# Tensor-engine filler matmuls and reordered split and table work between the routing tail and the first expert block

A Trainium2 kernel in raw Bass, reviewed for correctness before it was run.

## The reference

~~~python
import jax, jax.numpy as jnp
from jax import lax
import numpy as np
D_MODEL = 1024
BATCH = 1
SEQ = 512
DEPTH = 1
DEC_BATCH = 1
DEC_SEQ = 1024
PAST_LEN = 128
D_MIX = D_MODEL
A_WIDTH = D_MIX // 2
B_WIDTH = D_MIX - A_WIDTH
CHUNK = 128
A_HEADS = 4
A_HEAD_DIM = A_WIDTH // A_HEADS
POOL_WINDOWS = (2, 4, 8, 16)
B_GROUPS = len(POOL_WINDOWS)
B_GROUP_DIM = B_WIDTH // B_GROUPS
N_GROUPS = 4
EXPERTS_PER_GROUP = 8
N_EXPERTS = N_GROUPS * EXPERTS_PER_GROUP
TOP_K = 2
D_EXPERT = D_MODEL // 2
ROW_BLOCK = 128
N_MOD = 6
LN_EPS = 1e-5
ALPHA = (2.0 * DEPTH) ** 0.25
BETA = (8.0 * DEPTH) ** -0.25
kernel_name = "hybrid_sgu_pool_hmoe_encoder"
def layer_norm(x, g, b):
    xf = x.astype(jnp.float32)
    mu = jnp.mean(xf, axis=-1, keepdims=True)
    xc = xf - mu
    var = jnp.mean(xc * xc, axis=-1, keepdims=True)
    return (xc * lax.rsqrt(var + LN_EPS) * g + b).astype(x.dtype)
def multiscale_pool(p):
    bsz, s, _ = p.shape
    pg = p.reshape(bsz, s, B_GROUPS, B_GROUP_DIM).astype(jnp.float32)
    cs = jnp.concatenate([jnp.zeros((bsz, 1, B_GROUPS, B_GROUP_DIM), jnp.float32),
                          jnp.cumsum(pg, axis=1)], axis=1)
    t = jnp.arange(s)
    outs = []
    for g, w in enumerate(POOL_WINDOWS):
        lo = jnp.clip(t - w // 2, 0, s)
        hi = jnp.clip(t + w // 2, 0, s)
        win_sum = cs[:, hi, g] - cs[:, lo, g]
        cnt = (hi - lo).astype(jnp.float32)[None, :, None]
        outs.append(win_sum / cnt - pg[:, :, g])
    return jnp.stack(outs, axis=2).astype(p.dtype)
def token_mixer(h, w_in, v_norm_g, v_norm_b, w_spatial, b_spatial, w_pool, pool_scale, w_out):
    bsz, s, _ = h.shape
    z = h @ w_in
    za = jax.nn.gelu(z[..., :2 * A_WIDTH])
    u = za[..., :A_WIDTH]
    v = layer_norm(za[..., A_WIDTH:], v_norm_g, v_norm_b)
    v = v.reshape(bsz, s // CHUNK, CHUNK, A_HEADS, A_HEAD_DIM)
    v = jnp.einsum('hqp,bnphc->bnqhc', w_spatial, v) + b_spatial.T[:, :, None]
    a_out = u * v.reshape(bsz, s, A_WIDTH)
    pooled = multiscale_pool(z[..., 2 * A_WIDTH:])
    b_out = jnp.einsum('bsgc,gcd->bsgd', pooled, w_pool).reshape(bsz, s, B_WIDTH) * pool_scale
    return jnp.concatenate([a_out, b_out], axis=-1) @ w_out
def grouped_experts(h, e_id, e_w, w_gate_up, w_down):
    t_tok, d = h.shape
    tk = t_tok * TOP_K
    flat_e = e_id.reshape(-1)
    flat_w = e_w.reshape(-1)
    order = jnp.argsort(flat_e)
    sorted_e = flat_e[order]
    sorted_tok = (order // TOP_K).astype(jnp.int32)
    sorted_w = flat_w[order].astype(h.dtype)
    counts = jnp.bincount(flat_e, length=N_EXPERTS)
    padded = (counts + ROW_BLOCK - 1) // ROW_BLOCK * ROW_BLOCK
    seg_start = jnp.cumsum(counts) - counts
    pad_end = jnp.cumsum(padded)
    pad_start = pad_end - padded
    dest = pad_start[sorted_e] + jnp.arange(tk) - seg_start[sorted_e]
    n_blocks = -(-(tk + N_EXPERTS * (ROW_BLOCK - 1)) // ROW_BLOCK)
    rows = n_blocks * ROW_BLOCK
    buf_tok = jnp.full((rows,), t_tok, jnp.int32).at[dest].set(sorted_tok)
    buf_w = jnp.zeros((rows,), h.dtype).at[dest].set(sorted_w)
    block_e = jnp.minimum(jnp.searchsorted(pad_end, jnp.arange(n_blocks) * ROW_BLOCK, side='right'),
                          N_EXPERTS - 1)
    h_pad = jnp.concatenate([h, jnp.zeros((1, d), h.dtype)], axis=0)
    def block_fn(args):
        tok, w, e = args
        xb = h_pad[tok]
        gu = xb @ w_gate_up[e]
        y = (jax.nn.silu(gu[:, :D_EXPERT]) * gu[:, D_EXPERT:]) @ w_down[e]
        return y * w[:, None]
    yb = lax.map(block_fn, (buf_tok.reshape(n_blocks, ROW_BLOCK),
                            buf_w.reshape(n_blocks, ROW_BLOCK), block_e))
    out = jnp.zeros((t_tok + 1, d), h.dtype).at[buf_tok].add(yb.reshape(rows, d))
    return out[:t_tok]
def hierarchical_moe(h, w_route_group, b_route_group, w_route_expert, b_route_expert, w_gate_up, w_down):
    t_tok = h.shape[0]
    g_logits = (h @ w_route_group).astype(jnp.float32) + b_route_group
    g_prob = jax.nn.softmax(g_logits, axis=-1)
    g_idx = jnp.argmax(g_logits, axis=-1)
    g_w = jnp.take_along_axis(g_prob, g_idx[:, None], axis=-1)[:, 0]
    e_logits = (h @ w_route_expert).astype(jnp.float32).reshape(t_tok, N_GROUPS, EXPERTS_PER_GROUP) + b_route_expert
    e_logits = jnp.take_along_axis(e_logits, g_idx[:, None, None], axis=1)[:, 0]
    top_v, top_j = lax.top_k(e_logits, TOP_K)
    e_w = jax.nn.softmax(top_v, axis=-1) * g_w[:, None]
    e_id = g_idx[:, None].astype(jnp.int32) * EXPERTS_PER_GROUP + top_j.astype(jnp.int32)
    return grouped_experts(h, e_id, e_w, w_gate_up, w_down)
def encoder_layer(x, c, w_ada, b_ada, w_in, v_norm_g, v_norm_b, w_spatial, b_spatial, w_pool, pool_scale,
                  w_out, ln1_g, ln1_b, w_route_group, b_route_group, w_route_expert, b_route_expert,
                  w_gate_up, w_down, ln2_g, ln2_b):
    bsz, s, d = x.shape
    mod = (jax.nn.silu(c) @ w_ada + b_ada).reshape(bsz, 1, N_MOD, d)
    sh1, sc1, g1, sh2, sc2, g2 = (mod[:, :, i] for i in range(N_MOD))
    h = x * (1 + sc1) + sh1
    mix = token_mixer(h, w_in, v_norm_g, v_norm_b, w_spatial, b_spatial, w_pool, pool_scale, w_out)
    x = layer_norm(ALPHA * x + g1 * mix, ln1_g, ln1_b)
    h = x * (1 + sc2) + sh2
    y = hierarchical_moe(h.reshape(bsz * s, d), w_route_group, b_route_group, w_route_expert,
                         b_route_expert, w_gate_up, w_down).reshape(bsz, s, d)
    return layer_norm(ALPHA * x + g2 * y, ln2_g, ln2_b)
def trunk(x, c, w_ada, b_ada, w_in, v_norm_g, v_norm_b, w_spatial, b_spatial, w_pool, pool_scale,
          w_out, ln1_g, ln1_b, w_route_group, b_route_group, w_route_expert, b_route_expert,
          w_gate_up, w_down, ln2_g, ln2_b):
    for l in range(DEPTH):
        x = encoder_layer(x, c, w_ada[l], b_ada[l], w_in[l], v_norm_g[l], v_norm_b[l], w_spatial[l],
                          b_spatial[l], w_pool[l], pool_scale[l], w_out[l], ln1_g[l], ln1_b[l],
                          w_route_group[l], b_route_group[l], w_route_expert[l], b_route_expert[l],
                          w_gate_up[l], w_down[l], ln2_g[l], ln2_b[l])
    return x
def setup_inputs(seed: int = 0) -> dict:
    key = jax.random.key(seed)
    ks = jax.random.split(key, 26)
    L = DEPTH
    def nrm(k, shape, s):
        return jax.random.normal(k, shape, jnp.float32) * s
    return {
        "x_prompt": nrm(ks[0], (BATCH, SEQ, D_MODEL), 1.0),
        "x_sample": nrm(ks[1], (DEC_BATCH, DEC_SEQ, D_MODEL), 1.0),
        "c_prompt": nrm(ks[2], (BATCH, D_MODEL), 1.0),
        "c_sample": nrm(ks[3], (DEC_BATCH, D_MODEL), 1.0),
        "w_ada": nrm(ks[4], (L, D_MODEL, N_MOD * D_MODEL), D_MODEL ** -0.5),
        "b_ada": nrm(ks[5], (L, N_MOD * D_MODEL), 0.02),
        "w_in": nrm(ks[6], (L, D_MODEL, 2 * A_WIDTH + B_WIDTH), D_MODEL ** -0.5),
        "v_norm_g": 1.0 + nrm(ks[7], (L, A_WIDTH), 0.02),
        "v_norm_b": nrm(ks[8], (L, A_WIDTH), 0.02),
        "w_spatial": nrm(ks[9], (L, A_HEADS, CHUNK, CHUNK), CHUNK ** -0.5),
        "b_spatial": 1.0 + nrm(ks[10], (L, A_HEADS, CHUNK), 0.1),
        "w_pool": nrm(ks[11], (L, B_GROUPS, B_GROUP_DIM, B_GROUP_DIM), B_GROUP_DIM ** -0.5),
        "pool_scale": 1.0 + nrm(ks[12], (L, B_WIDTH), 0.1),
        "w_out": nrm(ks[13], (L, D_MIX, D_MODEL), BETA * D_MIX ** -0.5),
        "ln1_g": 1.0 + nrm(ks[14], (L, D_MODEL), 0.02),
        "ln1_b": nrm(ks[15], (L, D_MODEL), 0.02),
        "w_route_group": nrm(ks[16], (L, D_MODEL, N_GROUPS), D_MODEL ** -0.5),
        "b_route_group": nrm(ks[17], (L, N_GROUPS), 0.01),
        "w_route_expert": nrm(ks[18], (L, D_MODEL, N_EXPERTS), D_MODEL ** -0.5),
        "b_route_expert": nrm(ks[19], (L, N_GROUPS, EXPERTS_PER_GROUP), 0.01),
        "w_gate_up": nrm(ks[20], (L, N_EXPERTS, D_MODEL, 2 * D_EXPERT), D_MODEL ** -0.5),
        "w_down": nrm(ks[21], (L, N_EXPERTS, D_EXPERT, D_MODEL), BETA * D_EXPERT ** -0.5),
        "ln2_g": 1.0 + nrm(ks[22], (L, D_MODEL), 0.02),
        "ln2_b": nrm(ks[23], (L, D_MODEL), 0.02),
    }
def reference(x_prompt, x_sample, c_prompt, c_sample, w_ada, b_ada, w_in, v_norm_g, v_norm_b, w_spatial,
              b_spatial, w_pool, pool_scale, w_out, ln1_g, ln1_b, w_route_group, b_route_group,
              w_route_expert, b_route_expert, w_gate_up, w_down, ln2_g, ln2_b):
    y_prompt = trunk(x_prompt, c_prompt, w_ada, b_ada, w_in, v_norm_g, v_norm_b, w_spatial, b_spatial,
                     w_pool, pool_scale, w_out, ln1_g, ln1_b, w_route_group, b_route_group,
                     w_route_expert, b_route_expert, w_gate_up, w_down, ln2_g, ln2_b)
    y_sample = trunk(x_sample, c_sample, w_ada, b_ada, w_in, v_norm_g, v_norm_b, w_spatial, b_spatial,
                     w_pool, pool_scale, w_out, ln1_g, ln1_b, w_route_group, b_route_group,
                     w_route_expert, b_route_expert, w_gate_up, w_down, ln2_g, ln2_b)
    return (y_prompt, y_sample)
_drawn_inputs = setup_inputs
def setup_inputs(seed=0):
    import zlib
    import numpy as np
    out = dict(_drawn_inputs(seed))
    spreads = {}
    factors = {'v_norm_g': 5.944,
     'v_norm_b': 8.0,
     'b_route_group': 20.694,
     'b_route_expert': 13.566,
     'ln2_g': 7.961,
     'ln2_b': 8.214,
     'b_spatial': 3.036,
     'pool_scale': 2.76}
    for name, (base, spread) in spreads.items():
        noise = np.random.default_rng([zlib.crc32(name.encode()), seed]).standard_normal(out[name].shape)
        drawn = base * np.exp(spread * noise) if base else spread * noise
        out[name] = __import__('jax').numpy.asarray(drawn.astype(out[name].dtype))
    for name, factor in factors.items():
        out[name] = (out[name] * factor).astype(out[name].dtype)
    return out
~~~

## The kernel before

This version passed the check below.

Parts that the change does not touch are left out, as marked.

~~~python
from contextlib import ExitStack
import concourse.bass as bass
from concourse import mybir
F32 = mybir.dt.float32
F32R = mybir.dt.float32r
I32 = mybir.dt.int32
ACT = mybir.ActivationFunctionType
ALU = mybir.AluOpType
AX = mybir.AxisListType
P = 128
D = 1024
KD = D // P
SEQS = (512, 1024)
T = sum(SEQS)
NT = T // P
SEQ_TILES = ((0, SEQS[0] // P), (SEQS[0] // P, NT))
AW = D // 2
HEADS = 4
WINDOWS = (2, 4, 8, 16)
NG = 4
EPG = 8
NE = NG * EPG
DE = D // 2
KE = DE // P
NMOD = 6
EPS = 1e-5
ALPHA = 2.0 ** 0.25
PAIRS = 2 * T
MAXBLK = (PAIRS + NE * P) // P
TAB = MAXBLK + 2
EBLK = T // P
COLS = NE * EBLK
NO_ROW = 4096.0
FAR = 1e30
F_SLOTS = 4
F_BANKS = 4
GU_SLOTS = 7
DN_SLOTS = 4
ADA_N = 256
CB = 2 * KD
NCOL = CB + HEADS + len(WINDOWS)
PT = 2 * P
NP = T // PT
FIRST_PAIRS, LAST_PAIRS = (0, 2), (1, 5)
EDGE = 8
HALO = 16
PW = HALO + PT + EDGE
ADA0_SLOTS = 3
WIN_SLOTS = 3
N_OPEN = 2
POINTS = ((0, "k6"), (0, "k7"),
# ... lines 52 to 54 left out
POINT_BANK = {"k6": 6, "k7": 7, "u1": 2, "u3": 3, "p1": 4, "p3": 5}
POINT_ORDER = ("k6", "k7", "u1", "u3", "p1", "p3")
N_LATE = len(POINTS)
# ... lines 58 to 75 left out
def encoder(nc, ins, outs):
    ctx = ExitStack()
    with ctx:
        names = []
        def sem(name):
            names.append(name)
            return ctx.enter_context(nc.semaphore(name))
# ... lines 83 to 95 left out
        KB = 1024
# ... lines 97 to 292 left out
        ps = [ctx.enter_context(nc.psum_tensor(f"bank{b}", [P, 512], F32)) for b in range(8)]
        mod_d = nc.dram_tensor("mod_rows", (2, NMOD * D), F32).ap()
        h2_d = nc.dram_tensor("h2_rows", (1 + T, D), F32).ap()
        x1_d = nc.dram_tensor("x1_rows", (T, D), F32).ap()
        y_d = nc.dram_tensor("y_rows", (PAIRS, D), F32).ap()
# ... lines 298 to 308 left out
        S = {n: sem(n) for n in (
# ... lines 310 to 352 left out
        def _(sp):
# ... lines 354 to 497 left out
            for n in range(DN_SLOTS):
                load_dn(n // 2, n % 2)
            sp.wait_ge(S["eid_ready"], 1)
            n_blocks = sp.value_load(block_n[0:1, 0:1], min_val=NE, max_val=MAXBLK)
            def expert_of(i):
                return sp.value_load(block_e[0:1, bass.ds(i, 1)], min_val=0, max_val=NE - 1)
            def refill(i, first=False):
                e, e_next = expert_of(i), expert_of(i + 1)
                with sp.If(e < e_next):
# ... lines 507 to 522 left out
            with sp.Fori(1, n_blocks) as i:
                refill(i)
            sp.wait_ge(S["gu_used"], 4 * n_blocks)
            sp.wait_ge(S["g2_added"], 16)
            sp.wait_ge(S["x1_stored"], 16 * NT)
# ... lines 528 to 530 left out
            for t in range(NT):
                sp.dma_start(fin[t][:], x1_d[bass.ds(t * P, P), :]).then_inc(x1_loaded[t // 4], 16)
            sp.wait_ge(S["y_scattered"], n_blocks * 16)
            for t in range(NT):
                s = t % F_SLOTS
# ... lines 536 to 540 left out
        def _(pool):
            st = Steps(pool, S["pool_steps"], S["pool_carrier"])
            st.done(pool.memset(ident[:], 0.0))
            st.sync()
            nc.gpsimd.affine_select(out=ident[:], in_=ident[:], compare_op=ALU.not_equal, fill=1.0, base=0,
                                    pattern=[[-1, P]], channel_multiplier=1).then_inc(S["ident_made"], 1)
            st.done(pool.memset(half_neg[:], -0.5))
            nc.gpsimd.iota(edge_i[:], pattern=[[1, EDGE]], base=0, channel_multiplier=0,
                           allow_small_or_imprecise_dtypes=True).then_inc(S["edge_iota"], 1)
            pool.wait_ge(S["ada_made"], KD + N_OPEN)
            pool.memset(sp_l[:], 1.0).then_inc(S["spl_ones"], 1)
# ... lines 552 to 566 left out
            def routing_consts():
# ... lines 568 to 574 left out
                for dst, pattern, at, step in ((iota_c[:], [[1, COLS]], 0, 0), (iota_p[:], [[0, 1]], 0, 1), (tiles128[:], [[P, EBLK]], 0, 0),
                                               (rev[:], [[-1, NE]], NE, 0), (first_row[:], [[T, NE]], 0, 0),
                                               (vals[:, 0, :], [[P, NT]], 1, 1), (vals[:, 1, :], [[-P, NT]], -1, -1)):
                    nc.gpsimd.iota(dst, pattern=pattern, base=at, channel_multiplier=step,
                                   allow_small_or_imprecise_dtypes=True).then_inc(S["rt_consts"], 1)
            pool.wait_ge(S["mod_init"], 32)
            add_rows(0, "k6")
# ... lines 582 to 601 left out
            def column(i):
                return pool.value_load(block_c[0:1, bass.ds(i, 1)], min_val=0, max_val=COLS - 1)
            def gather(i, first=False):
                if not first:
                    pool.wait_ge(S["gathered"], 16 * i)
                    pool.wait_ge(S["xgT_made"], i)
                nc.gpsimd.tensor_copy(g_idx[:], table_g[:, bass.ds(0 if first else column(i), 1)]).then_inc(S["idx_ready"], 1)
                pool.wait_ge(S["idx_ready"], i + 1)
                pool.sem_inc(S["pool_carrier"], 1)
                nc.gpsimd.indirect_dma_start(out=xg[:], out_offset=None, in_=h2_d,
                                             in_offset=bass.IndirectOffsetOnAxis(ap=g_idx[:, 0:1], axis=0)).then_inc(S["gathered"], 16)
            def scatter(i):
# ... lines 614 to 619 left out
                nc.gpsimd.indirect_dma_start(out=y_d, out_offset=bass.IndirectOffsetOnAxis(ap=s_idx[:, 0:1], axis=0),
                                             in_=y_sb[:], in_offset=None, bounds_check=PAIRS - 1,
                                             oob_is_err=False).then_inc(S["y_scattered"], 16)
            gather(0, first=True)
            pool.wait_ge(S["g2_row"], 2)
            nc.gpsimd.dma_start(mod_d[:, 5 * D:], g2_rows[:], accum_op=ALU.add).then_inc(S["g2_added"], 16)
            pool.wait_ge(S["eid_ready"], 1)
            n_blocks = pool.value_load(block_n[0:1, 0:1], min_val=NE, max_val=MAXBLK)
            last_block = pool.value_load(block_n[0:1, 1:2], min_val=NE - 1, max_val=MAXBLK - 1)
            gather(1)
            gather(2)
            gather(3)
            pool.wait_ge(S["tab_ready"], 2)
            scatter(0)
            with pool.Fori(2, n_blocks) as i:
                gather(i + 2)
                scatter(i - 1)
            scatter(last_block)
            pool.wait_ge(S["gathered"], 16 * (n_blocks + 2))
            pool.sem_inc(S["pool_carrier"], 1)
            for t in range(NT):
# ... lines 641 to 643 left out
        def _(act):
# ... lines 645 to 844 left out
            high_xT(0)
            act.wait_ge(S["eid_ready"], 1)
            act.wait_ge(S["g2_added"], 16)
            n_blocks = act.value_load(block_n[0:1, 0:1], min_val=NE, max_val=MAXBLK)
            last_block = act.value_load(block_n[0:1, 1:2], min_val=NE - 1, max_val=MAXBLK - 1)
            def expert_of(i):
                return act.value_load(block_e[0:1, bass.ds(i, 1)], min_val=0, max_val=NE - 1)
            def expert_block(i, first=False):
                e, e_next = expert_of(i), expert_of(i + 1)
                with act.If(e < e_next):
# ... lines 855 to 858 left out
                with act.If(e < e_next):
                    high_gu(e_next, 3)
                if first:
                    for c in range(2):
                        high_dn(0, c)
# ... lines 864 to 868 left out
                high_aT(i)
            expert_block(0, first=True)
            expert_block(1)
            with act.Fori(2, n_blocks) as i:
                expert_block(i)
            act.wait_ge(S["dn_used"], 2 * last_block)
            for t in range(NT):
                for c in range(2):
                    last = nc.scalar.activation(diag[:, c, t, :], ident[:], ACT.Copy, scale=wts[:, c, t:t + 1])
            last.then_inc(S["w_act"], 1)
            take_y(last_block)
            def f_store(t, lo=0, hi=D):
                q = 0 if t < SEQ_TILES[0][1] else 1
# ... lines 882 to 898 left out
        def _(dve):
# ... lines 900 to 917 left out
            dve.wait_ge(S["ident_made"], 1)
            nv.tensor_tensor(pair_sum[:], ident[0:4, 0:2], ident[0:4, 2:4], ALU.add).then_inc(S["c_low"], 1)
            dve.wait_ge(S["c_ready"], 2)
            nv.tensor_tensor(c_hl[:, :, 2:4], ps[6][:, 0:2 * KD].rearrange("p (s k) -> p k s", s=2),
# ... lines 922 to 938 left out
            def k_low(k):
                dve.wait_ge(S["k_high"], k + 1)
                nv.tensor_tensor(hT_l[0][:, k, :], h_raw[0][:, k, :], hT_h[0][:, k, :].bitcast(F32), ALU.subtract).then_inc(S["k_low"], 1)
            def next_pair(k, bank):
                return modulate_k(1, k, ps[bank][:, PT:2 * PT])
            low_ada0(0)
            dve.wait_ge(S["cols_ready"], 1)
# ... lines 946 to 1009 left out
            def pool_p(i):
# ... lines 1011 to 1015 left out
                for level in range(len(WINDOWS)):
# ... lines 1017 to 1019 left out
                    n -= 2 * b
                for e, here, first in ((0, i in FIRST_PAIRS, 0), (1, i in LAST_PAIRS, PT - EDGE)):
                    if here:
                        for g, w in enumerate(WINDOWS):
                            c = slice(first + HALO - w // 2, first + HALO - w // 2 + EDGE)
                            st.done(nv.tensor_tensor(abuf[:, g, c], abuf[:, g, c], edge_w[:, e, g, :], ALU.mult))
                        st.sync()
                        for g, w in enumerate(WINDOWS):
                            c = slice(first + HALO - w // 2, first + HALO - w // 2 + EDGE)
                            st.done(nv.tensor_tensor(abuf[:, g, c], abuf[:, g, c], pbuf[:, g, first + HALO:first + HALO + EDGE], ALU.subtract))
                for g, w in enumerate(WINDOWS):
                    c = slice(lo + HALO - w // 2, hi + HALO - w // 2)
# ... lines 1032 to 1039 left out
            def b_out(i):
# ... lines 1041 to 1047 left out
                last.then_inc(S["b_copied"], 1)
            def edge_out(i, bank, n):
                dve.wait_ge(S["fb_made"], n)
                nv.tensor_tensor(z2T[:, i, 4:8, PT - EDGE:PT], ps[bank][:, 0:4 * EDGE].rearrange("p (g m) -> p g m", g=4),
                                 cols[:, CB + HEADS:NCOL, None].to_broadcast([P, 4, EDGE]), ALU.mult).then_inc(S["fb_copied"], 1)
            def low_z(t, s, pair):
# ... lines 1054 to 1137 left out
            def select(j):
                a, b = 2 * j, 2 * j + 2
                G, E = logits[:, a:b, 0:NG], logits[:, a:b, NG:NG + NE]
# ... lines 1141 to 1223 left out
            st.done(nv.tensor_reduce(le_at[:], ended_at[:], AX.X, ALU.max))
            st.done(nv.tensor_copy(block_n[:, 0:1], ps[5][0:1, NE:NE + 1]))
            st.done(nv.tensor_scalar(block_n[:, 1:2], ps[5][0:1, NE:NE + 1], -1.0, None, ALU.add))
            step(nv.tensor_scalar(e_col[:, 0:1], le_n[:], float(NE - 1), None, ALU.min))
            step(nv.tensor_tensor(since[:], iota_p[0:TAB, :], le_at[:], ALU.subtract))
# ... lines 1229 to 1231 left out
            st.done(nv.tensor_tensor(g_a[:], logits[:, :, 0:NG], gmax[:, :, None].to_broadcast([P, NT, NG]), ALU.subtract))
            st.sync()
            nv.tensor_tensor(ex[:], v12[:, 1, :], v12[:, 0, :], ALU.subtract).then_inc(S["list_dve"], 1)
            dve.wait_ge(S["list_pe"], 3)
            st.done(nv.tensor_copy(block_e[:], ps[5][0:1, 0:TAB]))
            nv.tensor_copy(block_c[:], ps[5][0:1, TAB:2 * TAB]).then_inc(S["eid_ready"], 1)
            st.sync()
            def low_gu(e, c):
                dve.wait_ge(S["gu_split_h"], 4 * e + c + 1)
                nv.tensor_tensor(gu_slot(gu_l, e, c), gu_slot(gu_raw, e, c), gu_slot(gu_h, e, c).bitcast(F32), ALU.subtract).then_inc(S["gu_split_l"], 1)
            def low_dn(e, c):
                dve.wait_ge(S["dn_split_h"], 2 * e + c + 1)
                nv.tensor_tensor(dn_slot(dn_l, e, c), dn_slot(dn_raw, e, c), dn_slot(dn_h, e, c).bitcast(F32), ALU.subtract).then_inc(S["dn_split_l"], 1)
            def gate(i):
                dve.wait_ge(S["silu_made"], i + 1)
                if not (isinstance(i, int) and i == 0):
                    dve.wait_ge(S["aT_e_made"], i)
                nv.tensor_tensor(act_a[:], ps[1][:], act_s[:], ALU.mult).then_inc(S["act_ready"], 1)
            def low_aT(i):
                dve.wait_ge(S["aT_h_made"], i + 1)
                nv.tensor_tensor(aT_l[:], ps[4][:].rearrange("p (k m) -> p k m", k=KE), aT_h[:].bitcast(F32), ALU.subtract).then_inc(S["aT_l_made"], 1)
            def low_xT(i):
                dve.wait_ge(S["xT_h_made"], i + 1)
                for b in range(2):
                    last = nv.tensor_tensor(xT_l[:, 4 * b:4 * b + 4, :], ps[2 + b][:].rearrange("p (k m) -> p k m", k=4),
                                            xT_h[:, 4 * b:4 * b + 4, :].bitcast(F32), ALU.subtract)
                last.then_inc(S["xT_l_made"], 1)
            n_blocks = dve.value_load(block_n[0:1, 0:1], min_val=NE, max_val=MAXBLK)
            def expert_of(i):
                return dve.value_load(block_e[0:1, bass.ds(i, 1)], min_val=0, max_val=NE - 1)
            for c in range(3):
                low_gu(0, c)
            low_xT(0)
            low_gu(0, 3)
            def scatter_table():
                v = ps[7][:, 0:COLS]
                st.done(nv.tensor_tensor(tab_neg[:], v, tab_neg[:], ALU.max))
                step(nv.tensor_scalar(tab_u[:], v, 0.0, float(T), ALU.is_lt, ALU.mult))
                step(nv.tensor_tensor(tab_neg[:], tab_neg[:], tab_u[:], ALU.add))
                step(nv.tensor_scalar(tab_u[:], v, 0.0, NO_ROW, ALU.is_equal, ALU.mult))
                nv.scalar_tensor_tensor(table_s[:], tab_neg[:], -1.0, tab_u[:], ALU.add, ALU.add).then_inc(S["tab_ready"], 1)
            def weights():
                dve.wait_ge(S["w_act"], 1)
                st.done(nv.tensor_reduce(gw[:], g_a[:], AX.X, ALU.add))
                step(nv.tensor_scalar(den[:], ex[:], 1.0, None, ALU.add))
                step(nv.tensor_tensor(den[:], den[:], gw[:], ALU.mult))
                step(nv.reciprocal(wts[:, 0, :], den[:]))
                step(nv.tensor_tensor(wts[:, 1, :], wts[:, 0, :], ex[:], ALU.mult))
            def expert_block(i, first=False):
                e, e_next = expert_of(i), expert_of(i + 1)
                with dve.If(e < e_next):
                    for c in range(3):
                        low_gu(e_next, c)
                if first:
                    scatter_table()
                gate(i)
                low_xT(i + 1)
                with dve.If(e < e_next):
                    low_gu(e_next, 3)
                if first:
                    for c in range(2):
                        low_dn(0, c)
                    weights()
                else:
                    with dve.If(expert_of(i - 1) < e):
                        for c in range(2):
                            low_dn(e, c)
                low_aT(i)
            expert_block(0, first=True)
            with dve.Fori(1, n_blocks) as i:
                expert_block(i)
            dve.wait_ge(S["last_loaded"], 64)
            def f_residual(t):
                q, bank = 0 if t < SEQ_TILES[0][1] else 1, 2 * (t % F_BANKS)
                dve.wait_ge(S["y_summed"], t + 1)
                for b in range(2):
                    c = slice(512 * b, 512 * (b + 1))
                    last = nv.tensor_tensor(gated[:, c], ps[bank + b][:], g2b[q][:, c], ALU.mult)
                last.then_inc(S["f_gated"], 1)
                dve.wait_ge(S["f_gated"], t + 1)
                dve.wait_ge(x1_loaded[t // 4], 64)
                nv.scalar_tensor_tensor(fin[t][:], fin[t][:], ALPHA, gated[:], ALU.mult, ALU.add, accum_out=f_sum[:, t:t + 1]).then_inc(S["f_taken"], 1)
                dve.wait_ge(S["f_taken"], t + 1)
                nv.tensor_scalar(f_mean[:, t:t + 1], f_sum[:, t:t + 1], -1.0 / D, None, ALU.mult).then_inc(S["f_centre"], 1)
            def f_variance(t):
                dve.wait_ge(S["f_squared"], t + 1)
                nv.tensor_scalar(f_varr[:, t:t + 1], f_sqsum[:, t:t + 1], 1.0 / D, EPS, ALU.mult, ALU.add).then_inc(S["f_var"], 1)
            def f_gain(t):
                dve.wait_ge(S["f_centre"], t + 1)
                nv.scalar_tensor_tensor(fin[t][:], fin[t][:], f_mean[:, t:t + 1], ln2_g[:], ALU.add, ALU.mult).then_inc(S["f_gained"], 1)
            def f_scale(t, lo=0, hi=D):
                dve.wait_ge(S["f_gained"], t + 1)
                dve.wait_ge(S["f_rstd_made"], t + 1)
                nv.scalar_tensor_tensor(fin[t][:, lo:hi], fin[t][:, lo:hi], f_rstd[:, t:t + 1], ln2_b[:, lo:hi], ALU.mult, ALU.add).then_inc(S["f_ready"], 1)
            for t in range(NT):
                f_residual(t)
                if t >= 1:
                    f_variance(t - 1)
                    f_gain(t - 1)
                if t >= 2:
                    f_scale(t - 2)
            f_variance(NT - 1)
            f_gain(NT - 1)
            f_scale(NT - 2)
            for b in range(2):
                f_scale(NT - 1, 512 * b, 512 * (b + 1))
        @block.tensor
        def _(pe):
            mm = nc.tensor.matmul
            def three(out, lh, ll, rh, rl, start, stop):
                mm(out, lh, rh, start=start, stop=False)
                mm(out, lh, rl, start=False, stop=False)
                return mm(out, ll, rh, start=False, stop=stop)
            def transposes(t, banks, x):
                for k in range(KD):
                    last = nc.tensor.transpose(ps[banks + k // 4][:, (k % 4) * P:(k % 4 + 1) * P], x[:, k * P:(k + 1) * P], ident[:])
                last.then_inc(S["xT_made"], 1)
            def chunk(bank, j, part, k, s, start, stop):
                out, c = ps[bank + j // 2][:, j % 2 * PT:(j % 2 + 1) * PT], slice(part * AW + j * P, part * AW + (j + 1) * P)
                mm(out, win_h[:, k, c], hT_h[s][:, k, :], start=start, stop=False)
                mm(out, win_h[:, k, c], hT_l[s][:, k, :], start=False, stop=False)
                return mm(out, win_l[:, k, c], hT_h[s][:, k, :], start=False, stop=stop)
            def v_part(half, k, s, start, stop):
                c, m = slice(AW, 2 * AW), slice(half * P, (half + 1) * P)
                return three(ps[4 + half][:], hT_h[s][:, k, m], hT_l[s][:, k, m], win_h[:, k, c], win_l[:, k, c], start, stop)
            def ada0_mm(k):
                if k == 1:
                    pe.wait_ge(S["cols_ready"], 1)
                if k >= 2:
                    pe.wait_ge(S["k_low"], k - 1)
                if k == KD + 1:
                    pe.wait_ge(S["h_ready"], 2)
                pe.wait_ge(S["ada_l_made"], k + 1)
                for kk in range(KD):
                    mm(ps[6 + k % 2][0:4, 0:ADA_N], c_hl[:, kk, :], ada0_h[k % 2][:, kk, :], start=kk == 0, stop=False)
                    last = mm(ps[6 + k % 2][0:4, 0:ADA_N], c_hl[:, kk, :], ada0_l[k % ADA0_SLOTS][:, kk, :], start=False, stop=kk == KD - 1)
                last.then_inc(S["ada_made"], 1)
            def mod_columns(k):
                pe.wait_ge(S["mod_hl_made"], k + 1)
                for c in range(2):
                    last = mm(ps[6 + k % 2][:, 2 * c:2 * c + 2], mod_hl[k % 2][:, c * P:(c + 1) * P], pair_sum[:], start=True, stop=True)
                last.then_inc(S["mod_cols"], 1)
            def next_pair(k, bank):
                if k == 0:
                    pe.wait_ge(S["x_loaded"], 64)
                for a, x in enumerate((xs, xs_b)):
                    last = nc.tensor.transpose(ps[bank][:, PT + a * P:PT + (a + 1) * P], x[:, k * P:(k + 1) * P], ident[:])
                if k >= KD - 2:
                    last.then_inc(S["xT_made"], 1)
            def late_mm(i, where):
                if (i, where) in POINTS:
# ... lines 1383 to 1385 left out
                    for kk in range(KD):
                        mm(out, c_hl[:, kk, :], ada_h[:, kk, :], start=kk == 0, stop=False)
                        last = mm(out, c_hl[:, kk, :], ada_l[slot][:, kk, :], start=False, stop=kk == KD - 1)
                    last.then_inc(S["late_made"], 1)
            def spatial(i):
                pe.wait_ge(S["v_normed"], 2 * i + 2)
                for h in range(HEADS):
                    for a in range(2):
                        c = h % 2 * PT + a * P
                        last = mm(ps[4 + h // 2][:, c:c + P], v_sb[:, a, h * P:(h + 1) * P], w_spT[:, h, :], start=True, stop=True)
                last.then_inc(S["s_made"], 1)
            def spatial_weights(j):
                if j == 0:
                    pe.wait_ge(S["wsp_loaded"], 16)
                    pe.wait_ge(S["v_gelu"], 2)
                    for h in range(HEADS):
                        last = nc.tensor.transpose(ps[4][:, h * P:(h + 1) * P], w_spT[:, h, :], ident[:])
                    last.then_inc(S["wspT_made"], 1)
                elif j == 1:
                    pe.wait_ge(S["wspT_ready"], 1)
                    mm(ps[5][0:1, :], half_neg[:], w_spT[:].rearrange("p h q -> p (h q)"), start=True, stop=True).then_inc(S["rowsum_made"], 1)
                elif j == 2:
                    pe.wait_ge(S["rowsum_ready"], 1)
                    pe.wait_ge(S["sp_rows_loaded"], 32)
                    for h in range(HEADS):
                        last = mm(ps[4][:, h * P:(h + 1) * P], sp_l[:, h * P:(h + 1) * P], sp_r[:, h * P:(h + 1) * P], start=True, stop=True)
                    last.then_inc(S["off_made"], 1)
                else:
                    pe.wait_ge(S["off_ready"], 1)
            def w_pool_mm(i):
                pe.wait_ge(S["pooled"], i + 1)
                lo = pooled_from(i)
                for g, w in enumerate(WINDOWS):
                    c = g % 2 * PT + EDGE
                    last = mm(ps[6 + g // 2][:, c + lo:c + PT - EDGE], w_pool[:, g, :], abuf[:, g, lo + HALO - w // 2:PT - EDGE + HALO - w // 2], start=True, stop=True)
                last.then_inc(S["b_made"], 1)
            def edge_mm(bank):
                for g, w in enumerate(WINDOWS):
                    last = mm(ps[bank][:, g * EDGE:(g + 1) * EDGE], w_pool[:, g, :], abuf[:, g, PT - EDGE + HALO - w // 2:PT + HALO - w // 2], start=True, stop=True)
                last.then_inc(S["fb_made"], 1)
            pe.wait_ge(S["ident_made"], 1)
            pe.wait_ge(S["c_silu"], 1)
            nc.tensor.transpose(ps[6][:, 0:2 * KD], c_act[:], ident[0:2 * KD, 0:2 * KD]).then_inc(S["cT_made"], 1)
            pe.wait_ge(S["x_loaded"], 32)
            transposes(0, 0, xs)
            transposes(1, 2, xs_b)
            pe.wait_ge(S["rows_loaded"], 48)
            nc.tensor.transpose(ps[7][:, 0:NCOL], col_rows[:], ident[0:NCOL, 0:NCOL]).then_inc(S["colsT_made"], 1)
            pe.wait_ge(S["c_low"], 2)
            ada0_mm(0)
            mod_columns(0)
            for k in range(KD):
                pe.wait_ge(S["k_low"], k + 1)
                pe.wait_ge(S["win_l_made"], k + 1)
                first, end = k == 0, k == KD - 1
                for j in range(4):
                    last = chunk(0, j, 0, k, 0, first and j % 2 == 0, end and j % 2 == 1)
                    if end and j % 2:
                        last.then_inc(S["u_made"], 1)
# ... lines 1445 to 1452 left out
                for half in range(2):
                    last = v_part(half, k, 0, first, end)
                    if end:
                        last.then_inc(S["v_made"], 1)
                for j in range(4):
                    last = chunk(2, j, 2, k, 0, first and j % 2 == 0, end and j % 2 == 1)
                    if end and j % 2:
                        last.then_inc(S["p_made"], 1)
# ... lines 1461 to 1509 left out
            def h2_transposes(t):
# ... lines 1511 to 1515 left out
                for k in range(KD):
                    last = nc.tensor.transpose(ps[4 + k // 4][:, (k % 4) * P:(k % 4 + 1) * P], h2[:, k * P:(k + 1) * P], ident[:])
                last.then_inc(S["h2T_made"], 1)
            def mix_half(t, b, first=False):
                s = t % 2
                if b == 0:
# ... lines 1522 to 1524 left out
                for k in range(KD):
                    if first:
                        pe.wait_ge(S["wout_l_made"], KD // 2 * b + k // 2 + 1)
                    last = three(ps[2 * s + b][:], z2_h[s][:, k, :], z2_l[s][:, k, :], wout_h[:, k, 2 * b, :], wout_l[:, k, 2 * b, :], k == 0, k == KD - 1)
                if b == 1:
                    last.then_inc(S["mix_made"], 1)
            def route(t):
# ... lines 1532 to 1534 left out
                for k in range(KD):
                    last = mm(ps[6][:, 0:NG + NE], h2T[:, k, :], router_w[:, k, :], start=k == 0, stop=k == KD - 1)
                last.then_inc(S["logit_made"], 1)
            def rank(j):
                out = ps[4][:, 0:2 * NE]
                pe.wait_ge(S["h2T_copied"], min(2 * j + 3, NT))
                pe.wait_ge(S["sel_ready"], 2 * j + 2)
                mm(out, tri[:], both[:].rearrange("p t e -> p (t e)"), start=True, stop=False)
                mm(out, ones[:], earlier[:].rearrange("p t e -> p (t e)"), start=False, stop=True).then_inc(S["ranked"], 1)
            def pick(j):
                for c in range(2):
                    for t in range(2):
                        pe.wait_ge(S["pick_ready"], 5 * j + 2 * c + t + 2)
                        last = mm(ps[7][:, 0:COLS], pick_in[:, c, t, :], pick_v[:, c, t, :], start=j + c + t == 0, stop=j == 5 and c + t == 2)
                last.then_inc(S["picked"], 1)
            def g2_part(n0, n1):
                pe.wait_ge(S["g2_loaded"], 32)
                pe.wait_ge(S["res_ready"], NT - 1)
                for n in range(n0, n1):
                    b, k = n // KD, n % KD
                    last = mm(ps[b][0:2, :], c_cols[:, k, :], g2_raw[b][:, k, :], start=k == 0, stop=k == KD - 1)
                if n1 == 2 * KD:
                    last.then_inc(S["g2_made"], 1)
            pe.wait_ge(S["u_gelu"], 2 * NP)
            for b in range(2):
                mix_half(0, b, first=True)
            spatial(NP - 1)
            pe.wait_ge(S["b_copied"], NP - 1)
            w_pool_mm(NP - 1)
            mix_half(1, 0)
            pe.wait_ge(S["b_copied"], NP)
            edge_mm(6)
            mix_half(1, 1)
            for t in range(2, NT):
                mix_half(t, 0)
                if t == 2:
                    h2_transposes(0)
                else:
                    route(t - 2)
                if t >= 4 and t % 2 == 0:
                    rank(t // 2 - 2)
                if t >= 5 and t % 2 == 1:
                    pick((t - 5) // 2)
                mix_half(t, 1)
                if t == 2:
                    pe.wait_ge(S["fb_copied"], 2)
                    route(0)
                h2_transposes(t - 1)
            rank(4)
            route(NT - 2)
            g2_part(0, 2)
            h2_transposes(NT - 1)
            g2_part(2, 3)
            route(NT - 1)
            pick(4)
            g2_part(3, 8)
            rank(5)
            pe.wait_ge(S["list_dve"], 1)
            mm(ps[5][0:NE, 0:EBLK], total[:], ones[:, 0:EBLK], start=True, stop=True).then_inc(S["list_pe"], 1)
            g2_part(8, 9)
            pick(5)
            pe.wait_ge(S["list_dve"], 2)
            mm(ps[5][0:TAB, 0:NE + 1], nblk_w[:], tri[0:NE, 0:NE + 1], start=True, stop=True).then_inc(S["list_pe"], 1)
            g2_part(9, 12)
            pe.wait_ge(S["list_dve"], 3)
            for v in range(2):
                last = mm(ps[5][0:1, v * TAB:(v + 1) * TAB], e_col[:, v:v + 1], ident[0:TAB, 0:TAB], start=True, stop=True)
            last.then_inc(S["list_pe"], 1)
            g2_part(12, 16)
            def x_transposes(i):
                pe.wait_ge(S["gathered"], 16 * (i + 1))
                if not (isinstance(i, int) and i == 0):
                    pe.wait_ge(S["xT_l_made"], i)
                for k in range(KD):
                    last = nc.tensor.transpose(ps[2 + k // 4][:, (k % 4) * P:(k % 4 + 1) * P], xg[:, k * P:(k + 1) * P], ident[:])
                last.then_inc(S["xgT_made"], 1)
            def gate_up(i, e):
                pe.wait_ge(S["xT_l_made"], i + 1)
                if isinstance(i, int) and i == 0:
                    pe.wait_ge(S["g2_row"], 2)
                else:
                    pe.wait_ge(S["act_ready"], i)
                for c in range(4):
                    pe.wait_ge(S["gu_split_l"], 4 * e + c + 1)
                    w_h, w_l = gu_slot(gu_h, e, c), gu_slot(gu_l, e, c)
                    for b in range(2):
                        n = slice(512 * b, 512 * (b + 1))
                        for k in range(2):
                            kk = 2 * c + k
                            last = three(ps[b][:], xT_h[:, kk, :], xT_l[:, kk, :], w_h[:, k, n], w_l[:, k, n], kk == 0, kk == KD - 1)
                    last.then_inc(S["gu_used"], 1)
            def a_transposes_e(i):
                pe.wait_ge(S["act_ready"], i + 1)
                if not (isinstance(i, int) and i == 0):
                    pe.wait_ge(S["aT_l_made"], i)
                for k in range(KE):
                    last = nc.tensor.transpose(ps[4][:, k * P:(k + 1) * P], act_a[:, k * P:(k + 1) * P], ident[:])
                last.then_inc(S["aT_e_made"], 1)
            def down(i, e):
                pe.wait_ge(S["aT_l_made"], i + 1)
                pe.wait_ge(S["y_ready"], i + 1)
                for c in range(2):
                    pe.wait_ge(S["dn_split_l"], 2 * e + c + 1)
                    w_h, w_l = dn_slot(dn_h, e, c), dn_slot(dn_l, e, c)
                    for b in range(2):
                        n = slice(512 * b, 512 * (b + 1))
                        for k in range(2):
                            kk = 2 * c + k
                            last = three(ps[5 + b][:], aT_h[:, kk, :], aT_l[:, kk, :], w_h[:, k, n], w_l[:, k, n], kk == 0, kk == KE - 1)
                    last.then_inc(S["dn_used"], 1)
            def expert_of(i):
                return pe.value_load(block_e[0:1, bass.ds(i, 1)], min_val=0, max_val=NE - 1)
            x_transposes(0)
            gate_up(0, 0)
            x_transposes(1)
            a_transposes_e(0)
            pe.wait_ge(S["eid_ready"], 1)
            n_blocks = pe.value_load(block_n[0:1, 0:1], min_val=NE, max_val=MAXBLK)
            last_block = pe.value_load(block_n[0:1, 1:2], min_val=NE - 1, max_val=MAXBLK - 1)
            with pe.Fori(1, n_blocks) as i:
                e_before, e = expert_of(i - 1), expert_of(i)
                gate_up(i, e)
                x_transposes(i + 1)
                down(i - 1, e_before)
                a_transposes_e(i)
            down(last_block, NE - 1)
            pe.wait_ge(S["w_act"], 2)
            for t in range(NT):
                slot, bank = t % F_SLOTS, 2 * (t % F_BANKS)
                pe.wait_ge(y_loaded[slot], 32 * (t // F_SLOTS + 1))
                if t >= F_BANKS:
                    pe.wait_ge(S["f_gated"], t - F_BANKS + 1)
                for b in range(2):
                    n = slice(512 * b, 512 * (b + 1))
                    mm(ps[bank + b][:], diag[:, 0, t, :], y0[slot][:, n], start=True, stop=False)
                    last = mm(ps[bank + b][:], diag[:, 1, t, :], y1[slot][:, n], start=False, stop=True)
                last.then_inc(S["y_summed"], 1)
INPUTS = ["x_prompt", "x_sample", "c_prompt", "c_sample", "w_ada", "b_ada", "w_in", "v_norm_g", "v_norm_b",
          "w_spatial", "b_spatial", "w_pool", "pool_scale", "w_out", "ln1_g", "ln1_b", "w_route_group",
          "b_route_group", "w_route_expert", "b_route_expert", "w_gate_up", "w_down", "ln2_g", "ln2_b"]
OUTPUTS = [(1, 512, D), (1, 1024, D)]
def kernel(**inputs):
    import numpy as np
    from concourse import bacc
    from concourse.bass_utils import run_bass_kernel_spmd
    nc = bacc.Bacc("TRN2", target_bir_lowering=False, num_devices=1)
    arrays, ins = {}, {}
    for name in INPUTS:
        a = np.ascontiguousarray(inputs[name])
        arrays[f"in_{name}"] = a
        ins[name] = nc.dram_tensor(f"in_{name}", a.shape, mybir.dt.from_np(a.dtype), kind="ExternalInput").ap()
    outs = [nc.dram_tensor(f"out_{i}", shape, F32, kind="ExternalOutput").ap() for i, shape in enumerate(OUTPUTS)]
# ... lines 1687 to 1690 left out
~~~

## The change

The change aims to keep the tensor engine busy through the stalls between the last token-mixer tile and the first expert block, so that its clock does not drop. A helper `warm` issues identity matmuls into PSUM space that is not carrying results, and the `g2_part` pieces are regrouped around it. The vector engine makes `low_xT(0)` earlier and takes `scatter_table` off the path to the first `gate`. The block-count loads on the tensor engine move ahead of `gate_up(0, 0)`, so that the later loop starts without that wait.

~~~diff
--- before.py
+++ after.py
@@ -1258,12 +1258,13 @@
                 last.then_inc(S["xT_l_made"], 1)
             n_blocks = dve.value_load(block_n[0:1, 0:1], min_val=NE, max_val=MAXBLK)
             def expert_of(i):
                 return dve.value_load(block_e[0:1, bass.ds(i, 1)], min_val=0, max_val=NE - 1)
-            for c in range(3):
+            for c in range(2):
                 low_gu(0, c)
             low_xT(0)
-            low_gu(0, 3)
+            for c in range(2, 4):
+                low_gu(0, c)
             def scatter_table():
                 v = ps[7][:, 0:COLS]
                 st.done(nv.tensor_tensor(tab_neg[:], v, tab_neg[:], ALU.max))
                 step(nv.tensor_scalar(tab_u[:], v, 0.0, float(T), ALU.is_lt, ALU.mult))
@@ -1281,17 +1282,16 @@
                 e, e_next = expert_of(i), expert_of(i + 1)
                 with dve.If(e < e_next):
                     for c in range(3):
                         low_gu(e_next, c)
-                if first:
-                    scatter_table()
                 gate(i)
                 low_xT(i + 1)
                 with dve.If(e < e_next):
                     low_gu(e_next, 3)
                 if first:
                     for c in range(2):
                         low_dn(0, c)
+                    scatter_table()
                     weights()
                 else:
                     with dve.If(expert_of(i - 1) < e):
                         for c in range(2):
@@ -1337,8 +1337,11 @@
                 f_scale(NT - 1, 512 * b, 512 * (b + 1))
         @block.tensor
         def _(pe):
             mm = nc.tensor.matmul
+            def warm(bank, n):
+                for _ in range(n):
+                    mm(ps[bank][:, 0:P], ident[:], ident[:], start=True, stop=True)
             def three(out, lh, ll, rh, rl, start, stop):
                 mm(out, lh, rh, start=start, stop=False)
                 mm(out, lh, rl, start=False, stop=False)
                 return mm(out, ll, rh, start=False, stop=stop)
@@ -1581,22 +1584,24 @@
                     route(0)
                 h2_transposes(t - 1)
             rank(4)
             route(NT - 2)
-            g2_part(0, 2)
+            g2_part(0, 1)
+            warm(2, 4)
             h2_transposes(NT - 1)
-            g2_part(2, 3)
+            g2_part(1, 2)
             route(NT - 1)
             pick(4)
-            g2_part(3, 8)
+            g2_part(2, 6)
+            warm(6, 2)
             rank(5)
             pe.wait_ge(S["list_dve"], 1)
             mm(ps[5][0:NE, 0:EBLK], total[:], ones[:, 0:EBLK], start=True, stop=True).then_inc(S["list_pe"], 1)
-            g2_part(8, 9)
+            g2_part(6, 8)
             pick(5)
             pe.wait_ge(S["list_dve"], 2)
             mm(ps[5][0:TAB, 0:NE + 1], nblk_w[:], tri[0:NE, 0:NE + 1], start=True, stop=True).then_inc(S["list_pe"], 1)
-            g2_part(9, 12)
+            g2_part(8, 12)
             pe.wait_ge(S["list_dve"], 3)
             for v in range(2):
                 last = mm(ps[5][0:1, v * TAB:(v + 1) * TAB], e_col[:, v:v + 1], ident[0:TAB, 0:TAB], start=True, stop=True)
             last.then_inc(S["list_pe"], 1)
@@ -1644,14 +1649,15 @@
                     last.then_inc(S["dn_used"], 1)
             def expert_of(i):
                 return pe.value_load(block_e[0:1, bass.ds(i, 1)], min_val=0, max_val=NE - 1)
             x_transposes(0)
+            warm(6, 10)
+            pe.wait_ge(S["eid_ready"], 1)
+            n_blocks = pe.value_load(block_n[0:1, 0:1], min_val=NE, max_val=MAXBLK)
+            last_block = pe.value_load(block_n[0:1, 1:2], min_val=NE - 1, max_val=MAXBLK - 1)
             gate_up(0, 0)
             x_transposes(1)
             a_transposes_e(0)
-            pe.wait_ge(S["eid_ready"], 1)
-            n_blocks = pe.value_load(block_n[0:1, 0:1], min_val=NE, max_val=MAXBLK)
-            last_block = pe.value_load(block_n[0:1, 1:2], min_val=NE - 1, max_val=MAXBLK - 1)
             with pe.Fori(1, n_blocks) as i:
                 e_before, e = expert_of(i - 1), expert_of(i)
                 gate_up(i, e)
                 x_transposes(i + 1)
~~~

## The check

The check is the build for the chip, then a run in the instruction-level simulator with its race detector on. The run must end, and the outputs must be finite and agree with the reference within bounds. The ways it can end:

A. it passes
B. a data race: two accesses to the same memory (SBUF, PSUM or DRAM) that nothing orders, a PSUM bank conflict among them
C. a semaphore race: a wait that different increments can meet, or an increment or clear that is not ordered with a wait and can change what the wait sees
D. deadlock or hang: instructions wait on each other for ever, whether the build finds the cycle, the simulator stops, or the run times out
E. NaN or inf turns up in an output or on the way
F. wrong values: finite, but they differ from the reference by more than the check allows
G. a read of memory that was never written or still holds another tile's data, or an access out of bounds
H. the build refuses the kernel: no space, an operand or instruction that the hardware rules do not allow, or a check of the builder such as low-precision accumulation
I. the chip stops the program with an error

## The review, before the run

The riskiest part is the three `warm` calls. `warm` issues `mm(ps[bank][:, 0:P], ident[:], ident[:], start=True, stop=True)` with no wait of its own. Each call therefore needs the last reader of its bank to be ordered before it by something else.

**`warm(2, 4)`.** `mix_half` writes `ps[2 * s + b]` with `s = t % 2`, so tile 11 leaves its mix in banks 2 and 3. The nearest wait is in `g2_part`: `pe.wait_ge(S["res_ready"], NT - 1)`, which is 11. If `res_ready` counts one per tile, 11 covers tiles 0 to 10. That suits `g2_part`, which writes banks 0 and 1, last held by tile 10. Bank 2 needs 12.
- `h2_transposes(NT - 1)` would imply that tile 11's residual has been taken, but it comes after `warm`.
- Before it, `rank(4)` waits for `h2T_copied` 11 and `sel_ready` 10. These concern tile 10's transpose and the selection for tiles 8 and 9.
- They order tile 11's residual read only if the vector engine takes that residual before one of those increments. No visible line shows this.

**`warm(6, 2)`.** `route(NT - 1)` writes tile 11's logits to `ps[6][:, 0:NG + NE]`, columns 0 to 35. `warm` overwrites columns 0 to 127 of that bank. The wait that proves the logits were read is `sel_ready` 12, inside `rank(5)`, one line later. Between `route` and `warm` stand `pick(4)`, whose waits are `pick_ready` 22 to 25, and `g2_part(2, 6)`. The pick inputs for j=4 can be ready before the logits of tile 11 are read. Four g2 matmuls give time but no order. Bank 1 is free at both places, since g2 reaches it only at n=8, yet it was not chosen.

**`warm(6, 10)`.** This is safe: `rank(5)` has already waited for `sel_ready` 12, and `down(0)` writes bank 6 later from the same engine.

The PSUM page of the Trainium skill says that a tensor-engine write against another engine's read of one bank and quadrant is a collision, even at different columns.

**g2 pieces.** The ranges 0-1, 1-2, 2-6, 6-8, 8-12 and 12-16 are contiguous. `start` is at k=0 and `g2_made` fires once, at n1=16. Safe.

**`eid_ready` moved earlier.** The vector engine raises it after `list_pe` 3, which the tensor engine has already issued. It does not depend on `gate_up(0, 0)`. No cycle.

**`low_gu` and `low_xT` order.** `gu_split_l` still rises in the order c=0,1,2,3. The scalar engine reaches `high_xT(0)` without needing the vector engine's later chunks. `gate_up` waits for `xT_l_made` 1 and for each chunk. Safe.

**`scatter_table` moved later.** The pool engine waits for `tab_ready` 2 before `scatter(0)`, after `gather(3)`. `gather(3)` needs `xgT_made` 3, hence `x_transposes(2)`, hence `xT_l_made` 2, which is `low_xT(1)`. That is still before `scatter_table`, so there is no cycle.
- Bank 7 is untouched by the expert matmuls (banks 0 to 6), and the final sums come much later.
- The table is still finished before `low_aT(0)`, so the order towards `down(0)` and `y_sb` holds.
- If `tab_neg` or `tab_u` shared bytes with `act_a`, `dn_l` or `aT_h`, the move would break it. The layout is not shown.

**Shapes and numerics.** A 128x128 fp32 identity product into one bank is legal, and `ident` was written long before. Nothing uninitialised is read.

The least trusted places are `warm(6, 2)` and `warm(2, 4)`. Each overwrites a bank whose reader is proven finished only by a later wait.

Chances: A 36%, B 53%, C 1%, D 3%, E 1%, F 4%, G 1%, H 1%, I 0%.

Forecast: B

## The result

The version failed with a data race.

~~~text
PsumBankConflict: PSUM bank conflict (core 0): PE WRITE(bank2) and the earlier DVE READ(bank2) both use PSUM bank 2, partitions 0-31, and nothing orders them: the earlier instruction is DVE instruction #632 and engine PE is only synchronized with DVE instructions through #631. Two engines may not access one 2048-byte PSUM bank within the same 32-partition quadrant at the same time, reads included and whether or not their bytes overlap (here partitions 0-127 on DVE and 0-127 on PE): the bank is one single-ported RAM per partition and the hardware does not arbitrate. On trn2 the NEFF runs to completion and NRT reports TRAINIUM_NC_ERROR_TYPE_PSUM_COLLISION (NRT_EXEC_COMPLETED_WITH_ERR, code 1004), a colliding read can return corrupted data and a colliding Activation or DVE write is mostly dropped; measured for every pairing of a PE write, an Activation read or write and a DVE read or write in one block, clean across quadrants and across banks. Order the two with a semaphore wait, or put them on different banks. (neuron-cc's scheduler fences such pairs, in a pass concourse does not run; Tile serializes the accesses to each PSUM bank.)
Prior Instruction I-3346 : DVE TensorTensor wait:S[x1_stored]>=160 out=[dt.float32@res_138_set:[[1024, 128], [1, 512]]] in=[dt.float32@bank2_set:[[512, 128], [1, 512]], dt.float32@w_col_136_set+3584:[[12288, 128], [1, 512]]] op=AluOpType.mult  update:S[dve_steps]++1
Current Instruction I-6992 :  PE Matmult out=[dt.float32@bank2_set:[[512, 128], [1, 128]]] in=[dt.float32@ident_88_set:[[128, 128], [1, 128]], dt.float32@ident_88_set:[[128, 128], [1, 128]]] start_tensor_calc=True stop_tensor_calc=True tile_size=(128, 128) tile_position=(0, 0) 
~~~

## The repair

A later version passed the same check. Against the failing version:

~~~diff
--- before.py
+++ after.py
@@ -1580,25 +1580,25 @@
                     pick((t - 5) // 2)
                 mix_half(t, 1)
                 if t == 2:
                     pe.wait_ge(S["fb_copied"], 2)
                     route(0)
                 h2_transposes(t - 1)
             rank(4)
             route(NT - 2)
             g2_part(0, 1)
-            warm(2, 4)
+            warm(1, 4)
             h2_transposes(NT - 1)
             g2_part(1, 2)
             route(NT - 1)
             pick(4)
             g2_part(2, 6)
-            warm(6, 2)
+            warm(1, 2)
             rank(5)
             pe.wait_ge(S["list_dve"], 1)
             mm(ps[5][0:NE, 0:EBLK], total[:], ones[:, 0:EBLK], start=True, stop=True).then_inc(S["list_pe"], 1)
             g2_part(6, 8)
             pick(5)
             pe.wait_ge(S["list_dve"], 2)
             mm(ps[5][0:TAB, 0:NE + 1], nblk_w[:], tri[0:NE, 0:NE + 1], start=True, stop=True).then_inc(S["list_pe"], 1)
             g2_part(8, 12)
             pe.wait_ge(S["list_dve"], 3)
~~~

## Which parts matter

Each of these was run through the same check:

- only the part of the repair at lines 1589 to 1589 (from `warm(2, 4)`) of the failing version: failed with a data race ("PsumBankConflict: PSUM bank conflict (core 0): DVE READ(bank6) and the earlier PE WRITE(bank6) both use PSUM bank 6, partitions 0-31, and nothing orders them: the earlier instruction is PE instruction #2773 and engine DVE is only synchronized with PE instructions through #2763. Two engines may not access one 2048-byte PSUM bank within the same 32-partition quadrant at the same time, reads included and whether or not their bytes overlap (here partitions 0-127 on PE and 0-127 on DVE): the bank is one single-ported RAM per partition and the hardware does no")
- only the part of the repair at lines 1595 to 1595 (from `warm(6, 2)`) of the failing version: failed with a data race, as before

## Why

**The fault.** `warm` issues `mm(ps[bank][:, 0:P], ident[:], ident[:], start=True, stop=True)` and waits for nothing. It is safe only if something already orders the bank's last reader before it. Two of the three calls lack that order.

**`warm(2, 4)`, bank 2.** `mix_half` writes `ps[2 * s + b]` with `s = t % 2`, and NT is 12. The last odd tile is 11, so `mix_half(11, 0)` fills bank 2. The prior instruction in the message is a DVE multiply that reads all 512 columns of bank 2 and writes a `res` buffer.
- This must be tile 11's read. An earlier tile's read left unordered would already have met the write of `mix_half(11, 0)`, which the passing version also makes.
- Its wait, `x1_stored>=160`, is ten stores of 16, which fits tile 11 if `res` alternates between two buffers. Those lines are left out.
- Ahead of `warm`, `g2_part(0, 1)` waits for `res_ready` 11 (`NT - 1`). `rank(4)` waits for `h2T_copied` 11 and `sel_ready` 10. None of these reaches tile 11's residual.
- The message gives the gap as one instruction: the read is DVE #632, and PE is ordered only through #631.

**`warm(6, 2)`, bank 6.** `route(NT - 1)` puts tile 11's logits in `ps[6][:, 0:NG + NE]`, columns 0 to 35. `warm` then writes columns 0 to 127 of that bank. The run with only line 1589 repaired stops here: the PE write is #2773, and DVE is ordered with PE only through #2763.
- The gap of ten fits the code. After the last matmul of `route`, `pick(4)` issues four matmuls, `g2_part(2, 6)` four and `warm` two.
- On that count #2763 is the matmul that raises `logit_made`, and #2773 is the second filler.
- The message calls the PE write the earlier access. In that run the filler therefore came before the DVE read and would have replaced the logits with identity values.
- The wait that would cover the read, `sel_ready` 12, is in `rank(5)` on the next line.

**The repair.** Both calls move to bank 1. Tile 10 was the last mix in banks 0 and 1, and the `res_ready` wait in `g2_part(0, 1)` stands before the first filler. `g2_part` reaches bank 1 only at n=8 (`b, k = n // KD, n % KD`), after both fillers. Its first matmul there has `start=k == 0`, so the filler's data is discarded. No live data or pending reader remains in the bank, so this cures the fault and does not merely silence the checker.

Both lines are needed. With only line 1589 changed the run fails on bank 6. With only line 1595 changed it fails with a data race as before.

**Unrelated parts.** The repair leaves these alone, and the repaired version passes with them in place:
- `warm(6, 10)`, which follows `rank(5)`
- the new `g2_part` ranges
- the moved `eid_ready` wait
- the `low_gu` and `low_xT` order
- the moved `scatter_table`

**Not settled.** The lines that raise `res_ready` and `sel_ready`, those that wait for `logit_made`, and the first lines of `route` are left out, so it is not shown which wait carried PE to DVE #631. Adding waits for `res_ready` 12 and `sel_ready` 12 before the original calls might also work, at the price of stalls (not run). Nothing shows whether the fillers keep the clock up.

## On a chip

Yes, it can do harm. The PSUM page of the Trainium skill reports that a tensor-engine write against a vector-engine read of one bank and quadrant at the same time raises `PSUM_COLLISION` (status 1004) and mostly gives the reader wrong data. By the code, a filler that lands before the read also overwrites columns 0 to 127, which hold part of tile 11's mix in bank 2 and its logits in bank 6, so wrong values are possible even without an overlap in time.

## The review in hindsight

The review was right in letter and cause. The deciding step was to ask, for each `warm` call, which earlier wait proves the bank's last reader finished, and to put numbers on it: "Bank 2 needs 12" against the `res_ready` wait of 11. It also placed the proving wait for bank 6 after the filler, "inside `rank(5)`, one line later". Both places turned out to be real races, each shown by a run.

It judged `warm(6, 10)` safe by the same method, and that call stays in the passing version. It also noticed that "Bank 1 is free at both places", which is the bank the repair uses.

No real flaw stands in the reasoning. It rightly left open whether a hidden vector-engine order covered bank 2; the run showed that it did not.

## What to carry to other kernels

When filler matmuls are added to keep the tensor engine busy, treat each as a full PSUM write: name each other engine's last access to the bank and find a wait, earlier in the tensor engine's own stream, that covers it. A wait on the next line does not count, and neither does a wait whose count stops one tile short. Disjoint columns do not help, since the conflict is per bank and quadrant. Prefer a bank whose reader is already waited for and whose next real use begins with `start=True`.
